# A change to a kernel

A Trainium2 kernel in Tile. Each change is traced through the code before it is run; then its result is given, and at the end why.

## The inputs

From the reference program:

~~~python
D_MODEL = 1024
BATCH = 1
SEQ = 1024
DEPTH = 1
SSM_D_INNER = D_MODEL
SSM_HEAD_DIM = 64
SSM_HEADS = SSM_D_INNER // SSM_HEAD_DIM
SSM_GROUPS = 4
SSM_STATE = 128
SSM_CONV = 4
SSM_CHUNK = 128
SSM_CONV_DIM = SSM_D_INNER + 2 * SSM_GROUPS * SSM_STATE
ATT_D = D_MODEL
ATT_HEAD_DIM = 64
ATT_HEADS = ATT_D // ATT_HEAD_DIM
ATT_BLOCK = 128
RMS_EPS = 1e-6
IN_SPLITS = (SSM_D_INNER, SSM_CONV_DIM, SSM_HEADS, ATT_D, ATT_D, ATT_D, ATT_HEADS, ATT_D, D_MODEL, D_MODEL)
IN_COLS = SSM_D_INNER + SSM_CONV_DIM + SSM_HEADS + 4 * ATT_D + ATT_HEADS + 2 * D_MODEL
kernel_name = 'hybrid_ssd_fox_gated_merge'
_drawn_inputs = setup_inputs
def setup_inputs(seed: int = 0) -> dict:
    key = jax.random.key(seed)
    ks = jax.random.split(key, 16)
    f32 = jnp.float32
    nl = DEPTH
    nrm = jax.random.normal
    x = nrm(ks[0], (BATCH, SEQ, D_MODEL), f32)
    pre_norm_g = 1.0 + 0.05 * nrm(ks[1], (nl, D_MODEL), f32)
    w_in = nrm(ks[2], (nl, D_MODEL, IN_COLS), f32) * D_MODEL ** -0.5
    conv_w = nrm(ks[3], (nl, SSM_CONV, SSM_CONV_DIM), f32) * SSM_CONV ** -0.5
    conv_b = 0.02 * nrm(ks[4], (nl, SSM_CONV_DIM), f32)
    dt0 = jnp.exp(jax.random.uniform(ks[5], (nl, SSM_HEADS), f32, minval=math.log(1e-3), maxval=math.log(1e-1)))
    dt_bias = dt0 + jnp.log(-jnp.expm1(-dt0))
    a_log = jnp.log(jax.random.uniform(ks[6], (nl, SSM_HEADS), f32, minval=1.0, maxval=16.0))
    d_skip = 1.0 + 0.1 * nrm(ks[7], (nl, SSM_HEADS), f32)
    ssm_norm_g = 1.0 + 0.05 * nrm(ks[8], (nl, SSM_D_INNER), f32)
    fgate_b = jax.random.uniform(ks[9], (nl, ATT_HEADS), f32, minval=1.0, maxval=4.0)
    w_branch_ssm = nrm(ks[10], (nl, SSM_D_INNER, D_MODEL), f32) * SSM_D_INNER ** -0.5
    w_branch_att = nrm(ks[11], (nl, ATT_D, D_MODEL), f32) * ATT_D ** -0.5
    w_out = nrm(ks[12], (nl, D_MODEL, D_MODEL), f32) * D_MODEL ** -0.5
    post_norm_g = 1.0 + 0.05 * nrm(ks[13], (nl, D_MODEL), f32)
    return {'x': x, 'pre_norm_g': pre_norm_g, 'w_in': w_in, 'conv_w': conv_w, 'conv_b': conv_b,
            'dt_bias': dt_bias, 'a_log': a_log, 'd_skip': d_skip, 'ssm_norm_g': ssm_norm_g,
            'fgate_b': fgate_b, 'w_branch_ssm': w_branch_ssm, 'w_branch_att': w_branch_att,
            'w_out': w_out, 'post_norm_g': post_norm_g}
def setup_inputs(seed=0):
    import zlib
    import numpy as np
    out = dict(_drawn_inputs(seed))
    spreads = {}
    factors = {'conv_b': 2.977}
    for name, (base, spread) in spreads.items():
        noise = np.random.default_rng([zlib.crc32(name.encode()), seed]).standard_normal(out[name].shape)
        drawn = base * np.exp(spread * noise) if base else spread * noise
        out[name] = __import__('jax').numpy.asarray(drawn.astype(out[name].dtype))
    for name, factor in factors.items():
        out[name] = (out[name] * factor).astype(out[name].dtype)
    return out
~~~

## The kernel

This version passes the check below. Parts that the changes do not touch are left out, as marked.

~~~python
import itertools
from contextlib import ExitStack
import concourse.bass as bass
from concourse import mybir
from concourse._compat import with_exitstack
from concourse.masks import make_identity
F32 = mybir.dt.float32
F32R = mybir.dt.float32r
BF16 = mybir.dt.bfloat16
AF = mybir.ActivationFunctionType
ALU = mybir.AluOpType
AX = mybir.AxisListType
PSUM = bass.MemoryType.PSUM
P = 128
T = 1024
D = 1024
NK = D // P
KH = NK // 2
NT = T // P
HALF = 512
NG = 4
HEADS = 16
EPS = 1e-6
NEG = -1.0e30
# ... lines 25 to 44 left out
def _interleave(main, main_cost, fill, fill_cost):
    done = [0.0, 0.0]
    gens = [main, fill]
    cost = [main_cost, max(fill_cost, 1e-9)]
    live = [True, True]
    while any(live):
        w = 0 if done[0] / cost[0] <= done[1] / cost[1] else 1
        if not live[w]:
            w = 1 - w
        try:
            done[w] += next(gens[w])
        except StopIteration:
            live[w] = False
            done[w] = 1e9
def _chain(*gens):
    for g in gens:
        yield from g
def _run(gen):
    for _ in gen:
        pass
def half(ch):
    return slice(ch * HALF, (ch + 1) * HALF)
@with_exitstack
def hybrid_layer(ctx: ExitStack, tc, a, out):
    nc = tc.nc
    const = ctx.enter_context(tc.tile_pool(name="const", bufs=1))
    gp = ctx.enter_context(tc.tile_pool(name="gp", bufs=4))
    ident = const.tile([P, P], F32, name="ident")
    make_identity(nc, ident)
    onesr = const.tile([P, P], F32R, name="onesr")
    ones = onesr.bitcast(F32)
    nc.vector.memset(ones, 1.0)
    tri = const.tile([P, P], F32, name="tri")
    nc.gpsimd.affine_select(tri, ones, [[1, P]], ALU.is_ge, 0.0, base=0, channel_multiplier=-1)
    stri = const.tile([P, P], F32, name="stri")
# ... lines 80 to 84 left out
    preg = cst[:, 80:88]
    ng = cst[:, 88:96]
    dsk = cst[:, 96:104]
    alog = cst[:, 104:120]
    bdf = cst[0:32, 120:121]
    epst = const.tile([P, 1], F32, name="epst")
    nc.vector.memset(epst, EPS)
    warm = const.tile([P, 1], F32, name="warm")
    nc.scalar.activation(warm, epst, AF.Sqrt)
# ... lines 94 to 100 stand in the diff
    gs_dram = tc.dram_tile([NK, P, T], F32, name="gs_dram")
    ga_dram = tc.dram_tile([NK, P, T], F32, name="ga_dram")
    qh_dram = tc.dram_tile([NK, P, T], F32, name="qh_dram")
    ql_dram = tc.dram_tile([NK, P, T], F32, name="ql_dram")
    kh_dram = tc.dram_tile([NK, P, T], F32, name="kh_dram")
    kl_dram = tc.dram_tile([NK, P, T], F32, name="kl_dram")
    v_dram = tc.dram_tile([NK, P, NT, P], F32, name="v_dram")
    ys_dram = tc.dram_tile([NK, P, T], F32, name="ys_dram")
    ya_dram = tc.dram_tile([NK, P, T], F32, name="ya_dram")
# ... lines 110 to 120 stand in the diff
    xp = phase_a.enter_context(tc.tile_pool(name="xp", bufs=1))
    XOPS = ("b11", "b21", "-b22", "t1", "-t2", "t3", "t4")
    xop = {
        n: tuple(xp.tile([P, KH, HALF], F32R, name=f"x{i}{part}") for part in "hl") for i, n in enumerate(XOPS)
    }
    def column_halves(key):
        if key[0] == "v":
            quad, j = divmod(key[1], 2)
            return [a["wv"][quad, h][:, :, j * P : (j + 1) * P] for h in range(2)]
        u = a["wu"][_UNIT[key]]
        return [u[:, 0:KH, :], u[:, KH:NK, :]]
    class Pair:
# ... lines 133 to 135 left out
        def load(self, names):
            for n in names:
                t = wp.tile([P, KH, P], F32, tag="raw", bufs=6, name="raw")
                nc.sync.dma_start(t, column_halves(self.keys[int(n[1]) - 1])[int(n[2]) - 1])
                self.raw[n] = t
# ... lines 141 to 146 left out
            t = wp.tile([P, KH, P], F32, tag="sum", bufs=2, name="sum")
# ... lines 148 to 181 left out
        def give(self, unit, ch, ps, s=None, how=None):
# ... lines 183 to 242 left out
        def through(self, pair):
            last = max(n for n, (p, _) in enumerate(self.steps) if p is pair)
            while self.at <= last:
                self.step()
                yield 2.75
    def tanh_gate(dram, i):
        t = {}
        def dst(ch):
            t[ch] = small()
            return t[ch]
        def post(ch):
            nc.scalar.activation(t[ch], t[ch], AF.Tanh, scale=0.5)
            nc.sync.dma_start(dram[i, :, half(ch)], t[ch])
        return dst, post
    def silu_gate(dram, i):
        t = {}
        def dst(ch):
            t[ch] = small()
            return t[ch]
        def post(ch):
            th = small()
            nc.scalar.activation(th, t[ch], AF.Tanh, scale=0.5)
            nc.vector.scalar_tensor_tensor(th, th, 1.0, t[ch], ALU.add, ALU.mult)
            nc.sync.dma_start(dram[i, :, half(ch)], th)
        return dst, post
    def parts(hdram, ldram, i, scale):
        t = {}
        def dst(ch):
            t[ch] = small()
            return t[ch]
        def post(ch):
            hi = small()
            nc.scalar.activation(hi.bitcast(F32R), t[ch], AF.Copy, scale=scale)
            nc.vector.scalar_tensor_tensor(t[ch].bitcast(F32R), t[ch], scale, hi, ALU.mult, ALU.subtract)
# ... lines 277 to 290 stand in the diff
        df = [prop.tile([32, HALF], F32, name=f"df{n}") for n in range(2)]
        def tiles_of(hf):
            tiles = []
            for j in range(4):
                t = hf * 4 + j
                xt = pro.tile([P, D], F32, tag="xt", bufs=4, name="xt")
                nc.sync.dma_start(xt, a["x"][t * P : (t + 1) * P, :])
                sqt = pro.tile([P, D], BF16, tag="sqt", bufs=1, name="sqt")
                nc.scalar.activation(sqt, xt, AF.Square, accum_out=ss[:, t : t + 1])
                nc.scalar.activation(rstd[:, t : t + 1], ss[:, t : t + 1], AF.Sqrt, bias=epst, scale=1.0 / D)
# ... lines 301 to 304 left out
        def turned(tiles, k):
            pt = prop.tile([P, HALF], F32, tag="pt", bufs=2, name="pt")
# ... lines 307 to 309 left out
        def put(name, j, src, sign=1.0):
# ... lines 311 to 316 left out
        tiles = tiles_of(0)
# ... lines 318 to 322 left out
        tiles = tiles_of(1)
        for j in range(KH):
            hi2 = []
            for k in (j, j + KH):
                pt = turned(tiles, k)
# ... lines 328 to 332 left out
            t1 = small()
            nc.vector.tensor_tensor(t1, b12, b11, ALU.subtract)
            put("t1", j, t1)
            t2 = small()
            nc.vector.tensor_tensor(t2, b22, t1, ALU.subtract)
            put("-t2", j, t2, -1.0)
            t3 = small()
            nc.vector.tensor_tensor(t3, b22, b12, ALU.subtract)
            put("t3", j, t3)
# ... lines 342 to 430 stand in the diff
                if "u" not in st:
                    st["u"] = sp.tile([P, T + 4], F32, tag="u", bufs=2, name="u")
                    nc.vector.memset(st["u"][:, 0:3], 0.0)
                return st["u"][:, 3 + ch * HALF : 3 + (ch + 1) * HALF]
            def chunk(ch):
                if name not in groups[g]:
                    tag = name[0:2] if name[0] == "x" else name
                    groups[g][name] = sp.tile([P, T], F32, tag=tag, bufs=2 if name[0] == "x" else 1, name=name)
                d = groups[g][name][:, half(ch)]
                u, o = st["u"], ch * HALF
                nc.scalar.activation(
                    d, u[:, o + 3 : o + 3 + HALF], AF.Identity, scale=cw[:, tile_idx, 3:4],
                    bias=cb[:, tile_idx : tile_idx + 1],
# ... lines 444 to 464 left out
                tr = pp.tile([P, HALF], F32, tag="tr", bufs=2, name="tr_v")
# ... lines 466 to 471 left out
        def ssd(g):
            xs, bt, ct = [groups[g][f"xs{j}"] for j in range(2)], groups[g]["bt"], groups[g]["ct"]
# ... lines 474 to 476 left out
            for c in range(NT):
                cs = slice(c * P, (c + 1) * P)
                csb = sp.tile([P, 4, P], F32, tag="csb", bufs=2, name="csb")
                nc.sync.dma_start(csb, cs_dram[hs, cs].unsqueeze(0).to_broadcast([P, 4, P]))
                tr = pp.tile([P, HALF], F32, tag="tr", bufs=2, name="tr")
                nc.tensor.transpose(tr[:, 0:P], xs[0][:, cs], ident)
                nc.tensor.transpose(tr[:, P : 2 * P], xs[1][:, cs], ident)
                xdt = sp.tile([P, 4, 64], F32, tag="xdt", bufs=2, name="xdt")
                nc.vector.tensor_tensor(
                    xdt, tr[:, 0 : 2 * P].rearrange("p (h d) -> p h d", h=4),
                    dtn[:, c, hs].unsqueeze(2).to_broadcast([P, 4, 64]), ALU.mult,
                )
                nc.tensor.matmul(tr[:, 3 * P :], bt[:, cs], ct[:, cs], start=True, stop=True)
                cbm = sp.tile([P, P], F32, tag="cbm", bufs=2, name="cbm")
# ... lines 491 to 501 stand in the diff
                    nc.scalar.activation(ce, csb, AF.Exp)
                    nc.gpsimd.tensor_tensor(ce, ce, ct[:, cs].unsqueeze(1).to_broadcast([P, 4, P]), ALU.mult)
                if c < NT - 1:
                    nc.tensor.transpose(tr[:, 2 * P : 3 * P], bt[:, cs], ident)
                    bn = sp.tile([P, P], F32, tag="bn", bufs=2, name="bn")
                    nc.scalar.activation(bn, tr[:, 2 * P : 3 * P], AF.Copy)
                    xe = sp.tile([P, 4, 64], F32, tag="xe", bufs=1, name="xe")
                    nc.gpsimd.tensor_tensor(
                        xe, xdt, tend[:, c, hs].unsqueeze(2).to_broadcast([P, 4, 64]), ALU.mult
                    )
                    st = pp.tile([P, 4, 64], F32, tag="st", bufs=1, name="st")
# ... lines 513 to 546 left out
        def gate_and_norm(g):
            xs = [groups[g][f"xs{j}"] for j in range(2)]
            for ch in range(2):
                sl = half(ch)
                sq = []
                for j in range(2):
                    z = small()
                    nc.sync.dma_start(z, zg_dram[2 * g + j, :, sl])
                    nc.vector.tensor_tensor(xs[j][:, sl], xs[j][:, sl], z, ALU.mult)
                    nc.scalar.activation(z, xs[j][:, sl], AF.Square)
                    sq.append(z)
                nc.vector.tensor_tensor(sq[0], sq[0], sq[1], ALU.add)
# ... lines 559 to 577 stand in the diff
        for g in range(NG):
            inputs.append((
                Pair((("b", g), ("c", g)), (conv(g, "bt", 8 + g), conv(g, "ct", 12 + g))),
                Pair(
                    (("x", 2 * g), ("x", 2 * g + 1)),
                    tuple(conv(g, f"xs{j}", 2 * g + j) for j in range(2)),
                ),
# ... lines 585 to 779 stand in the diff
            def evac(ch, sl, ps, i=i):
                msr = small("msr")
                nc.sync.dma_start(msr, ms_dram[i, :, sl])
                m = small("m")
                nc.sync.dma_start(m, ga_dram[i, :, sl])
                nc.vector.scalar_tensor_tensor(m, m, 1.0, ps, ALU.add, ALU.mult)
                nc.vector.tensor_tensor(m, m, msr, ALU.add)
# ... lines 787 to 794 stand in the diff
        wol = fp.tile([P, NK - 3, D], F32R, name="wol")
        for k in range(3, NK):
            raw = wq.tile([P, D], F32, tag="raw", name="raw")
            nc.sync.dma_start(raw, a["wo"][k * P : (k + 1) * P, :])
            nc.scalar.activation(woh[:, k - 3, :], raw, AF.Copy)
            nc.vector.tensor_tensor(wol[:, k - 3, :], raw, woh[:, k - 3, :], ALU.subtract)
            wo.append((woh[:, k - 3, :], wol[:, k - 3, :]))
        postg = fp.tile([P, D], F32, name="postg")
        nc.gpsimd.dma_start(postg, a["postg"])
        def out_mm(po, t, k, chs=(0, 1)):
            tsl = slice(t * P, (t + 1) * P)
            wh, wl = wo[k]
            for ch in chs:
                sl = half(ch)
# ... lines 809 to 816 left out
            sq = fp.tile([P, HALF], F32, tag="sq", bufs=2, name="sq")
# ... lines 818 to 885 left out
~~~

## The check

Each version is built for the chip and then run in the instruction-level simulator with its race detector on. The run must end, and the outputs must be finite and agree with the reference within bounds. A version can fail by a data race, a semaphore race, a deadlock, NaN or inf, wrong values, a read of memory that it has not written, or a refusal by the build. The simulator fills memory that was never written with NaN and refuses most reads of bytes that still belong to an earlier tile. Tile gives a tile its slot at its first write; tiles of one tag take their slots in the order in which the code first writes them, while other ready work may be reordered; a deadlock over slots is found when the kernel is built.

## Change 1, to the kernel above

~~~diff
--- before.py
+++ after.py
@@ -94,7 +94,10 @@
     eps4 = const.tile([P, 1], F32, name="eps4")
     nc.vector.memset(eps4, 4.0 * EPS)
     nc.vector.tensor_scalar(cst[:, 0:80], cst[:, 0:80], 0.5, None, ALU.mult)
-    f_dram = tc.dram_tile([HEADS, 2, T], F32, name="f_dram")
+    f_dram = tc.dram_tile([HEADS, T], F32, name="f_dram")
+    st_dram = tc.dram_tile([NK, 4, T], F32, name="st_dram")
+    r_dram = tc.dram_tile([NG, T], F32, name="r_dram")
+    rr_dram = tc.dram_tile([NG, T], F32, name="rr_dram")
     cs_dram = tc.dram_tile([HEADS, T], F32, name="cs_dram")
     zg_dram = tc.dram_tile([NK, P, T], F32, name="zg_dram")
     za_dram = tc.dram_tile([NK, P, T], F32, name="za_dram")
@@ -110,11 +113,7 @@
     ms_dram = tc.dram_tile([NK, P, T], F32, name="ms_dram")
     def small(name="th"):
         return gp.tile([P, HALF], F32, tag="th", name=name)
-    dtn = const.tile([P, NT, 32], F32, name="dtn")
-    da = const.tile([P, NT, HEADS], F32, name="da")
-    tend = const.tile([P, NT, HEADS], F32, name="tend")
-    cdec = const.tile([P, NT, HEADS], F32, name="cdec")
-    cscol = const.tile([P, NT, HEADS], F32, name="cscol")
+    nfcol = const.tile([P, NT, HEADS], F32, name="nfcol")
     phase_a = ExitStack()
     wp = phase_a.enter_context(tc.tile_pool(name="wp", bufs=1))
     pj = phase_a.enter_context(tc.tile_pool(name="pj", bufs=1, space=PSUM))
@@ -277,14 +276,11 @@
             nc.sync.dma_start(hdram[i, :, half(ch)], hi)
             nc.sync.dma_start(ldram[i, :, half(ch)], t[ch])
         return dst, post
-    df_scope = ExitStack()
-    dfp = df_scope.enter_context(tc.tile_pool(name="dfp", bufs=1, reuse_waits="tile"))
-    wdf = dfp.tile([P, NK, 32], F32, name="wdf")
-    nc.sync.dma_start(wdf, a["wdf"])
-    dft = dfp.tile([32, T], F32, name="dft")
-    with tc.tile_pool(name="pro", bufs=1, reuse_waits="tile") as pro, tc.tile_pool(
-        name="prop", bufs=1, space=PSUM, reuse_waits="tile"
+    with tc.tile_pool(name="pro", bufs=1, reuse_waits="tile", side="right") as pro, tc.tile_pool(
+        name="prop", bufs=1, space=PSUM, reuse_waits="tile", side="right"
     ) as prop:
+        wdf = pro.tile([P, NK, 32], F32, name="wdf")
+        nc.scalar.dma_start(wdf, a["wdf"])
         ss = pro.tile([P, NT], F32, name="ss")
         rstd = pro.tile([P, NT], F32, name="rstd")
         low = pro.tile([P, NK, HALF], F32, name="low")
@@ -342,89 +338,103 @@
             nc.vector.tensor_tensor(t2, t2, b21, ALU.subtract)
             put("t4", j, t2)
             put("-b22", j, b22, -1.0)
+        dft = [small("dft") for n in range(2)]
         for n in range(2):
-            nc.scalar.activation(dft[:, half(n)], df[n], AF.Identity, bias=bdf)
-    def dt_and_f(pool, pp):
-        fc = pool.tile([HEADS, T], F32, name="fc")
-        fr = pool.tile([HEADS, 2, T], F32, name="fr")
-        csr = pool.tile([HEADS, T], F32, name="csr")
-        u = pool.tile([P, NT, 32], F32, name="u")
-        zz = pool.tile([P, NT, 32], F32, name="zz")
-        z2 = pool.tile([P, NT, 32], F32, name="z2")
-        w_ea = pool.tile([P, 256 + HEADS], F32, name="w_ea")
-        w = w_ea[:, 0:256].rearrange("p (c h) -> p c h", c=NT)
-        ea = w_ea[:, 256:]
-        nc.vector.tensor_scalar(ea, alog, -1.0, None, ALU.mult)
-        pt = pp.tile([P, HALF], F32, tag="tr", bufs=2, name="pt_df")
-        for c in range(NT):
-            nc.tensor.transpose(pt[:, c * 32 : (c + 1) * 32], dft[:, c * P : (c + 1) * P], ident[0:32, 0:32])
-        nc.vector.tensor_copy(u, pt[:, 0 : NT * 32].rearrange("p (c h) -> p c h", c=NT))
-        nc.vector.scalar_tensor_tensor(w, u, -1.0, u, ALU.mult, ALU.max)
-        nc.scalar.activation(w_ea, w_ea, AF.Exp, scale=-1.0)
-        nc.vector.tensor_scalar(zz, w, 2.0, None, ALU.add)
-        nc.vector.reciprocal(zz, zz)
-        nc.vector.tensor_tensor(zz, zz, w, ALU.mult)
-        nc.vector.tensor_tensor(z2, zz, zz, ALU.mult)
-        nc.vector.tensor_scalar(w, z2, 1.0 / 17.0, 1.0 / 15.0, ALU.mult, ALU.add)
-        for n in (13, 11, 9, 7, 5, 3, 1):
-            nc.vector.tensor_tensor(w, w, z2, ALU.mult)
-            nc.vector.tensor_scalar(w, w, 1.0 / n, None, ALU.add)
-        nc.vector.tensor_tensor(w, w, zz, ALU.mult)
-        nc.vector.tensor_scalar(z2[:, :, 0:16], u[:, :, 0:16], 0.0, None, ALU.max)
-        nc.vector.tensor_scalar(z2[:, :, 16:32], u[:, :, 16:32], 0.0, None, ALU.min)
-        nc.vector.scalar_tensor_tensor(
-            dtn[:, :, 0:16], w[:, :, 0:16], 2.0, z2[:, :, 0:16], ALU.mult, ALU.add
-        )
-        nc.vector.scalar_tensor_tensor(
-            dtn[:, :, 16:32], w[:, :, 16:32], -2.0, z2[:, :, 16:32], ALU.mult, ALU.add
-        )
-        nc.vector.scalar_tensor_tensor(
-            da, dtn[:, :, 0:16], -1.0, ea.unsqueeze(1).to_broadcast([P, NT, HEADS]), ALU.mult, ALU.mult
-        )
-        daf = da.rearrange("p c h -> p (c h)")
-        pe_ = pp.tile([P, HALF], F32, tag="tr", bufs=2, name="pt_te")
-        nc.tensor.matmul(pe_[:, 0:P], stri, daf, start=True, stop=True)
-        nc.tensor.matmul(pe_[:, P : 2 * P], ones, daf, start=True, stop=True)
-        nc.tensor.matmul(pe_[:, 2 * P : 3 * P], tri, daf, start=True, stop=True)
-        nc.scalar.activation(tend, pe_[:, 0:P].rearrange("p (c h) -> p c h", c=NT), AF.Exp)
-        nc.scalar.activation(cdec, pe_[:, P : 2 * P].rearrange("p (c h) -> p c h", c=NT), AF.Exp)
-        nc.scalar.activation(cscol, pe_[:, 2 * P : 3 * P].rearrange("p (c h) -> p c h", c=NT), AF.Copy)
-        for ch in range(2):
-            pc = pp.tile([P, HALF], F32, tag="tr", bufs=2, name="pt_cs")
-            for j in range(4):
-                nc.tensor.matmul(pc[0:HEADS, j * P : (j + 1) * P], da[:, ch * 4 + j, :], tri, start=True, stop=True)
-            nc.scalar.activation(csr[:, half(ch)], pc[0:HEADS, :], AF.Copy)
-        nc.sync.dma_start(cs_dram, csr)
-        for ch in range(2):
-            pf = pp.tile([P, HALF], F32, tag="tr", bufs=2, name="pt_f")
-            for j in range(4):
-                c = ch * 4 + j
-                nc.tensor.matmul(
-                    pf[0:HEADS, j * P : (j + 1) * P], dtn[:, c, 16:32], tri, start=True, stop=True
+            nc.scalar.activation(dft[n][0:32, :], df[n], AF.Identity, bias=bdf)
+    with tc.tile_pool(name="ssm", bufs=1, reuse_waits="tile", side="right") as sp, tc.tile_pool(
+        name="ssmp", bufs=1, space=PSUM, reuse_waits="tile", side="right"
+    ) as pp:
+        dtn = sp.tile([P, NT, 32], F32, name="dtn")
+        da = sp.tile([P, NT, HEADS], F32, name="da")
+        tend = sp.tile([P, NT, HEADS], F32, name="tend")
+        cdec = sp.tile([P, NT, HEADS], F32, name="cdec")
+        cscol = sp.tile([P, NT, HEADS], F32, name="cscol")
+        groups = [{} for _ in range(NG)]
+        def dt_and_f(pool):
+            def rows(tag, bufs):
+                t = pool.tile([P, 4, P], F32, tag=tag, bufs=bufs, name="rows")
+                return t.rearrange("p a b -> p (a b)")[0:HEADS, :]
+            pair = [
+                pool.tile([P, 4, P], F32, tag="csb", bufs=2, name="t").rearrange("p a b -> p (a b)") for _ in range(2)
+            ]
+            u, zz, z2, w = (
+                pair[n][:, o : o + 256].rearrange("p (c h) -> p c h", c=NT) for n in range(2) for o in (0, 256)
+            )
+            ea = pool.tile([P, HEADS], F32, name="ea")
+            nc.scalar.activation(ea, alog, AF.Exp)
+            pt = pp.tile([P, HALF], F32, tag="tr", bufs=2, name="pt_df")
+            for c in range(NT):
+                nc.tensor.transpose(
+                    pt[:, c * 32 : (c + 1) * 32], dft[c // 4][0:32, (c % 4) * P : (c % 4 + 1) * P], ident[0:32, 0:32]
                 )
-            for j in range(4):
-                c = ch * 4 + j
-                if c == 0:
-                    nc.vector.tensor_copy(fc[:, 0:P], pf[0:HEADS, 0:P])
-                else:
-                    nc.vector.tensor_scalar(
-                        fc[:, c * P : (c + 1) * P], pf[0:HEADS, j * P : (j + 1) * P],
-                        fc[:, c * P - 1 : c * P], None, ALU.add,
+            nc.vector.tensor_copy(u, pt[:, 0 : NT * 32].rearrange("p (c h) -> p c h", c=NT))
+            yield 1.0
+            nc.vector.scalar_tensor_tensor(w, u, -1.0, u, ALU.mult, ALU.max)
+            nc.scalar.activation(w, w, AF.Exp, scale=-1.0)
+            nc.vector.tensor_scalar(zz, w, 2.0, None, ALU.add)
+            nc.vector.reciprocal(zz, zz)
+            nc.vector.tensor_tensor(zz, zz, w, ALU.mult)
+            nc.vector.tensor_tensor(z2, zz, zz, ALU.mult)
+            yield 3.0
+            nc.vector.tensor_scalar(w, z2, 1.0 / 17.0, 1.0 / 15.0, ALU.mult, ALU.add)
+            for n in (13, 11, 9, 7, 5, 3, 1):
+                nc.vector.tensor_tensor(w, w, z2, ALU.mult)
+                nc.vector.tensor_scalar(w, w, 1.0 / n, None, ALU.add)
+            nc.vector.tensor_tensor(w, w, zz, ALU.mult)
+            yield 3.0
+            nc.vector.tensor_scalar(z2[:, :, 0:16], u[:, :, 0:16], 0.0, None, ALU.max)
+            nc.vector.tensor_scalar(z2[:, :, 16:32], u[:, :, 16:32], 0.0, None, ALU.min)
+            nc.vector.scalar_tensor_tensor(
+                dtn[:, :, 0:16], w[:, :, 0:16], 2.0, z2[:, :, 0:16], ALU.mult, ALU.add
+            )
+            nc.vector.scalar_tensor_tensor(
+                dtn[:, :, 16:32], w[:, :, 16:32], -2.0, z2[:, :, 16:32], ALU.mult, ALU.add
+            )
+            nc.vector.scalar_tensor_tensor(
+                da, dtn[:, :, 0:16], -1.0, ea.unsqueeze(1).to_broadcast([P, NT, HEADS]), ALU.mult, ALU.mult
+            )
+            yield 3.0
+            daf = da.rearrange("p c h -> p (c h)")
+            pe_ = pp.tile([P, HALF], F32, tag="tr", bufs=2, name="pt_te")
+            nc.tensor.matmul(pe_[:, 0:P], stri, daf, start=True, stop=True)
+            nc.tensor.matmul(pe_[:, P : 2 * P], ones, daf, start=True, stop=True)
+            nc.tensor.matmul(pe_[:, 2 * P : 3 * P], tri, daf, start=True, stop=True)
+            nc.scalar.activation(tend, pe_[:, 0:P].rearrange("p (c h) -> p c h", c=NT), AF.Exp)
+            nc.scalar.activation(cdec, pe_[:, P : 2 * P].rearrange("p (c h) -> p c h", c=NT), AF.Exp)
+            nc.scalar.activation(cscol, pe_[:, 2 * P : 3 * P].rearrange("p (c h) -> p c h", c=NT), AF.Copy)
+            for ch in range(2):
+                csr = rows("m4", 2)
+                pc = pp.tile([P, HALF], F32, tag="tr", bufs=2, name="pt_cs")
+                for j in range(4):
+                    nc.tensor.matmul(pc[0:HEADS, j * P : (j + 1) * P], da[:, ch * 4 + j, :], tri, start=True, stop=True)
+                nc.scalar.activation(csr, pc[0:HEADS, :], AF.Copy)
+                nc.sync.dma_start(cs_dram[:, half(ch)], csr)
+                yield 3.0
+            fc = [rows("ce", 1), rows("csb", 2)]
+            for ch in range(2):
+                pf = pp.tile([P, HALF], F32, tag="tr", bufs=2, name="pt_f")
+                for j in range(4):
+                    c = ch * 4 + j
+                    nc.tensor.matmul(
+                        pf[0:HEADS, j * P : (j + 1) * P], dtn[:, c, 16:32], tri, start=True, stop=True
                     )
-        nc.vector.tensor_scalar(fr[:, 0, :].bitcast(F32R), fc, -1.0, None, ALU.mult)
-        nc.vector.scalar_tensor_tensor(
-            fr[:, 1, :].bitcast(F32R), fc, -1.0, fr[:, 0, :], ALU.mult, ALU.subtract
-        )
-        nc.sync.dma_start(f_dram, fr)
-    with tc.tile_pool(name="dtp", bufs=1, reuse_waits="tile") as dtp, tc.tile_pool(
-        name="dtpp", bufs=1, space=PSUM, reuse_waits="tile"
-    ) as dtpp:
-        dt_and_f(dtp, dtpp)
-    df_scope.close()
-    with tc.tile_pool(name="ssm", bufs=1, reuse_waits="tile") as sp, tc.tile_pool(
-        name="ssmp", bufs=1, space=PSUM, reuse_waits="tile"
-    ) as pp:
-        groups = [{} for _ in range(NG)]
+                for j in range(4):
+                    c = ch * 4 + j
+                    o, w = fc[ch][:, j * P : (j + 1) * P], pf[0:HEADS, j * P : (j + 1) * P]
+                    if c == 0:
+                        nc.vector.tensor_scalar(o, w, -1.0, None, ALU.mult)
+                    else:
+                        before = fc[(c - 1) // 4][:, (c - 1) % 4 * P + P - 1 : (c - 1) % 4 * P + P]
+                        nc.vector.tensor_scalar(o, w, -1.0, before, ALU.mult, ALU.add)
+                nc.sync.dma_start(f_dram[:, half(ch)], fc[ch])
+                yield 3.0
+            pt = pp.tile([P, HALF], F32, tag="tr", bufs=2, name="pt_nf")
+            for c in range(NT):
+                nc.tensor.transpose(
+                    pt[:, c * HEADS : (c + 1) * HEADS], fc[c // 4][:, c % 4 * P : c % 4 * P + P], ident[0:HEADS, 0:HEADS]
+                )
+            nc.scalar.activation(nfcol, pt[:, 0 : NT * HEADS].rearrange("p (c h) -> p c h", c=NT), AF.Copy)
+            yield 1.0
         def conv(g, name, tile_idx):
             st = {"have": set()}
             def dst(ch):
@@ -491,11 +501,10 @@
                 nc.vector.tensor_tensor(cbm, tr[:, 3 * P :], tri, ALU.mult)
                 m4 = sp.tile([P, 4, P], F32, tag="m4", bufs=2, name="m4")
                 for h in range(4):
-                    nc.vector.tensor_scalar(
-                        m4[:, h, :], csb[:, h, :], cscol[:, c, 4 * g + h : 4 * g + h + 1], 0.0,
-                        ALU.subtract, ALU.min,
+                    nc.scalar.activation(
+                        m4[:, h, :], csb[:, h, :], AF.Relu, scale=-1.0, bias=cscol[:, c, 4 * g + h : 4 * g + h + 1]
                     )
-                nc.scalar.activation(m4, m4, AF.Exp)
+                nc.scalar.activation(m4, m4, AF.Exp, scale=-1.0)
                 nc.vector.tensor_tensor(m4, m4, cbm.unsqueeze(1).to_broadcast([P, 4, P]), ALU.mult)
                 if c > 0:
                     ce = sp.tile([P, 4, P], F32, tag="ce", bufs=1, name="ce")
@@ -559,19 +568,31 @@
                 sqp = wp.tile([P, 2, KH, P], F32R, tag="wop", bufs=4, name="sqp").rearrange("p a b c -> p a (b c)")
                 nc.scalar.activation(sqp[:, 0, :], sq[0], AF.Copy)
                 nc.vector.tensor_tensor(sqp[:, 1, :], sq[0], sqp[:, 0, :], ALU.subtract)
+                yield 2.0
                 pv = pp.tile([P, HALF], F32, tag="tr", bufs=2, name="pv")
                 for j in range(2):
                     nc.tensor.matmul(pv, onesr, sqp[:, j, :], start=(j == 0), stop=(j == 1))
-                r = sq[1]
-                nc.scalar.activation(r, pv, AF.Sqrt, bias=eps4, scale=1.0 / 256.0)
-                nc.vector.reciprocal(r, r)
+                row = sq[1][0:1, :]
+                nc.scalar.activation(row, pv[0:1, :], AF.Identity, bias=eps4[0:1, :], scale=1.0 / 256.0)
+                nc.sync.dma_start(r_dram[g : g + 1, sl], row)
+            rc = sp.tile([P, NT], F32, tag="rc", bufs=1, name="rc")
+            nc.sync.dma_start(rc, r_dram[g].rearrange("(b p) -> p b", p=P))
+            yield 2.0
+            nc.scalar.activation(rc, rc, AF.Sqrt)
+            nc.vector.reciprocal(rc, rc)
+            nc.sync.dma_start(rr_dram[g].rearrange("(b p) -> p b", p=P), rc)
+            yield 2.0
+            for ch in range(2):
+                sl = half(ch)
+                r = small()
+                nc.sync.dma_start(r, rr_dram[g : g + 1, sl].to_broadcast([P, HALF]))
                 for j in range(2):
                     i = 2 * g + j
-                    y = sq[0] if j else small()
                     nc.vector.scalar_tensor_tensor(
-                        y, xs[j][:, sl], ng[:, i : i + 1], r, ALU.mult, ALU.mult
+                        xs[j][:, sl], xs[j][:, sl], ng[:, i : i + 1], r, ALU.mult, ALU.mult
                     )
-                    nc.sync.dma_start(ys_dram[i, :, sl], y)
+                    nc.sync.dma_start(ys_dram[i, :, sl], xs[j][:, sl])
+                yield 1.0
         def both(kind, i, handler):
             return Pair(((kind, 2 * i), (kind, 2 * i + 1)), (handler(2 * i), handler(2 * i + 1)))
         inputs, fills = [], []
@@ -585,195 +606,178 @@
             ))
             fills.append([
                 both("z", g, lambda i: silu_gate(zg_dram, i)),
-                both("gs", g, lambda i: tanh_gate(gs_dram, i)),
-                both("v", g, values),
                 both("q", g, lambda i: parts(qh_dram, ql_dram, i, 0.125)),
                 both("k", g, lambda i: parts(kh_dram, kl_dram, i, 1.0)),
-                both("ga", g, lambda i: tanh_gate(ga_dram, i)),
-                both("za", g, lambda i: silu_gate(za_dram, i)),
+                both("v", g, values),
             ])
-        stream = Stream([p for g in range(NG) for p in (*inputs[g], *fills[g])])
+        late = [both("za", g, lambda i: silu_gate(za_dram, i)) for g in range(4)]
+        late += [both("gs", g, lambda i: tanh_gate(gs_dram, i)) for g in range(4)]
+        late += [both("ga", g, lambda i: tanh_gate(ga_dram, i)) for g in range(4)]
+        order = [p for g in range(NG) for p in (inputs[g][0], fills[g][0], inputs[g][1], *fills[g][1:])]
+        stream = Stream(order + late)
+        norm = dt_and_f(sp)
+        next(norm)
+        _run(stream.through(inputs[0][0]))
         for g in range(NG):
+            _interleave(norm, 10.0, stream.through(fills[g][0]), 2 * 19.25)
             _run(stream.through(inputs[g][1]))
-            _run(stream.through(fills[g][0]))
-            rest = 7 * (len(fills[g]) - (2 if g == NG - 1 else 1))
-            _interleave(ssd(g), 24.0, stream.through(fills[g][-2 if g == NG - 1 else -1]), 2.75 * rest)
-            gate_and_norm(g)
-        _run(stream.through(fills[-1][-1]))
-    phase_a.close()
-    wq = ctx.enter_context(tc.tile_pool(name="wq", bufs=2))
-    pmm = ctx.enter_context(tc.tile_pool(name="pmm", bufs=2, space=PSUM))
-    def load_split(src, shape):
-        raw = wq.tile(shape, F32, tag="raw", name="raw")
-        nc.sync.dma_start(raw, src)
-        wh = wq.tile(shape, F32R, tag="wh", bufs=3, name="wh")
-        nc.scalar.activation(wh, raw, AF.Copy)
-        wl = wq.tile(shape, F32R, tag="wl", bufs=3, name="wl")
-        nc.vector.tensor_tensor(wl, raw, wh, ALU.subtract)
-        return wh, wl
-    def product(src, xh, xl, evac):
-        wh, wl = load_split(src, [P, NK, P])
-        for ch in range(2):
-            sl = half(ch)
-            ps = pmm.tile([P, HALF], F32, tag="mm", name="ps_in")
-            for k in range(NK):
-                nc.tensor.matmul(ps, wh[:, k, :], xh[k][:, sl], start=(k == 0), stop=False)
-                nc.tensor.matmul(ps, wh[:, k, :], xl[k][:, sl], start=False, stop=False)
-                nc.tensor.matmul(ps, wl[:, k, :], xh[k][:, sl], start=False, stop=(k == NK - 1))
-            evac(ch, sl, ps)
-            yield 5.2
-    def split_rows(pool, dram, name):
-        yh = [pool.tile([P, T], F32R, name=f"{name}h{i}") for i in range(NK)]
-        yl = [pool.tile([P, T], F32R, name=f"{name}l{i}") for i in range(NK)]
-        for i in range(NK):
-            raw = wq.tile([P, T], F32, tag="raw", name="raw_y")
-            nc.sync.dma_start(raw, dram[i])
-            nc.scalar.activation(yh[i], raw, AF.Copy)
-            nc.vector.tensor_tensor(yl[i], raw, yh[i], ALU.subtract)
-        return yh, yl
-    brs = ExitStack()
-    bs = brs.enter_context(tc.tile_pool(name="brs", bufs=1, reuse_waits="tile", side="right"))
-    ysh, ysl = split_rows(bs, ys_dram, "ys")
-    def ssm_product(i):
-        def evac(ch, sl, ps):
-            g = small()
-            nc.sync.dma_start(g, gs_dram[i, :, sl])
-            nc.vector.scalar_tensor_tensor(g, g, 1.0, ps, ALU.add, ALU.mult)
-            nc.sync.dma_start(ms_dram[i, :, sl], g)
-        return product(a["wbs"][i], ysh, ysl, evac)
-    with tc.tile_pool(name="att", bufs=1, reuse_waits="tile") as ap, tc.tile_pool(
-        name="attp", bufs=1, space=PSUM, reuse_waits="tile"
+            _interleave(ssd(g), 24.0, stream.through(fills[g][3]), 3 * 19.25)
+            norm = gate_and_norm(g)
+        _interleave(norm, 10.0, stream.through(late[0]), 19.25)
+    with tc.tile_pool(name="att", bufs=1, reuse_waits="tile", side="right") as ap, tc.tile_pool(
+        name="attp", bufs=1, space=PSUM, reuse_waits="tile", side="right"
     ) as pp:
-        sets = []
-        for ch, n in ((0, 0), (0, 1), (1, 0)):
-            s = {
-                name: [ap.tile([P, HALF], F32R, name=f"{name}{e}_{ch}{n}") for e in range(2)]
-                for name in ("qa", "ka", "qb", "kb")
-            }
-            nc.vector.memset(s["qb"][1][0:64, :].bitcast(F32), 0.0)
-            nc.gpsimd.memset(s["kb"][1][0:64, :].bitcast(F32), 0.0)
-            nc.vector.memset(s["qb"][0][64:66, :].bitcast(F32), 1.0)
-            nc.vector.memset(s["qb"][1][0:2, :].bitcast(F32), 1.0)
-            sets.append(s)
-        identb = ap.tile([P, P], BF16, name="identb")
-        nc.vector.tensor_copy(identb, ident)
-        maskb = ap.tile([P, P], BF16, name="maskb")
-        mtmp = small("mtmp")
-        nc.vector.tensor_scalar(mtmp[:, 0:P], stri, 0.0, None, ALU.mult)
-        nc.gpsimd.affine_select(
-            mtmp[:, 0:P], mtmp[:, 0:P], [[-1, P]], ALU.is_ge, NEG, base=0, channel_multiplier=1
-        )
-        nc.vector.tensor_copy(maskb, mtmp[:, 0:P])
-        def operands(hp, ch):
-            return sets[hp % 2] if ch == 0 else sets[2]
-        def load(hp, ch):
-            s = operands(hp, ch)
-            sl = half(ch)
+        nmr = ap.tile([P, T], F32R, name="nmr")
+        nc.vector.memset(nmr.bitcast(F32), 0.0)
+        def att_heads(hp):
+            qk = {}
+            for n, dram in (("qh", qh_dram), ("kh", kh_dram), ("ql", ql_dram), ("kl", kl_dram)):
+                qk[n] = ap.tile([P, T], F32R, tag=n, name=n)
+                nc.sync.dma_start(qk[n].bitcast(F32), dram[hp])
+            fb = []
             for e in range(2):
-                r = slice(64 * e, 64 * e + 64)
-                o = slice(64 * (1 - e), 64 * (1 - e) + 64)
-                r0 = 64 * (1 - e)
-                nc.sync.dma_start(s["ka"][e][r, :].bitcast(F32), kh_dram[hp, r, sl])
-                nc.sync.dma_start(s["ka"][e][o, :].bitcast(F32), kh_dram[hp, r, sl])
-                nc.sync.dma_start(s["kb"][e][r, :].bitcast(F32), kl_dram[hp, r, sl])
-                nc.sync.dma_start(s["kb"][e][r0 : r0 + 2, :].bitcast(F32), f_dram[2 * hp + e, :, sl])
-                nc.sync.dma_start(s["qa"][e][r, :].bitcast(F32), qh_dram[hp, r, sl])
-                nc.sync.dma_start(s["qa"][e][o, :].bitcast(F32), ql_dram[hp, r, sl])
-                nc.sync.dma_start(s["qb"][e][r, :].bitcast(F32), qh_dram[hp, r, sl])
-        vs = {}
-        def load_v(hp):
-            vs[hp] = ap.tile([P, NT, P], F32, tag="v", bufs=2, name="v")
-            nc.sync.dma_start(vs[hp], v_dram[hp])
-        def att_heads(hp):
-            v = vs.pop(hp)
-            av = None
+                fb.append(ap.tile([P, T], F32, tag="w", bufs=2, name="fb"))
+                nc.sync.dma_start(fb[e], f_dram[2 * hp + e : 2 * hp + e + 1, :].to_broadcast([P, T]))
+            stat = ap.tile([P, 2, 2, NT], F32R, tag="stat", bufs=2, name="stat")
+            statf = stat.bitcast(F32)
+            rows = [slice(64 * e, 64 * e + 64) for e in range(2)]
             for i in range(NT - 1, -1, -1):
-                isl = slice(i % 4 * P, (i % 4 + 1) * P)
-                q = operands(hp, i // 4)
+                isl = slice(i * P, (i + 1) * P)
                 n = (i + 1) * P
-                spans = [(0, n)] if n <= HALF else [(0, HALF), (HALF, n)]
-                pts = []
+                mx = ap.tile([P, 2], F32, tag="mx", bufs=4, name="mx")
+                sf = [ap.tile([P, T], F32, tag="p", bufs=4, name="sf") for e in range(2)]
                 for e in range(2):
-                    kk = slice(0, 66) if e == 0 else slice(0, 128)
-                    nm = ap.tile([P, 3], F32, tag="nm", bufs=4, name="nm")
-                    sm = ap.tile([P, 2], F32, tag="sm", bufs=4, name="sm")
-                    ss_ = []
-                    for j, (c0, c1) in enumerate(spans):
-                        s = pp.tile([P, HALF], F32, tag="s", bufs=3, name="s")
-                        ss_.append(s)
-                        w = c1 - c0
-                        last = c1 == n
-                        k = operands(hp, j)
-                        nc.tensor.matmul(s[:, 0:w], q["qa"][e][:, isl], k["ka"][e][:, 0:w], start=True, stop=False)
+                    nc.gpsimd.affine_select(
+                        fb[e][:, isl], fb[e][:, isl], [[-1, P]], ALU.is_ge, NEG, base=0, channel_multiplier=1
+                    )
+                for c0 in range(0, n, HALF):
+                    c1 = min(c0 + HALF, n)
+                    w = c1 - c0
+                    s = [pp.tile([P, HALF], F32, tag="s", bufs=3, name="s") for e in range(2)]
+                    for m, (x, y) in enumerate((("qh", "kh"), ("qh", "kl"), ("ql", "kh"))):
+                        for e in range(2):
+                            nc.tensor.matmul(
+                                s[e][:, 0:w], qk[x][rows[e], isl], qk[y][rows[e], c0:c1],
+                                start=(m == 0), stop=(m == 2),
+                            )
+                    for e in range(2):
+                        nc.vector.tensor_tensor_reduce(
+                            sf[e][:, c0:c1], s[e][:, 0:w], fb[e][:, c0:c1], 1.0,
+                            -3.0e38 if c0 == 0 else mx[:, e : e + 1], ALU.add, ALU.max, mx[:, e : e + 1],
+                        )
+                nc.vector.tensor_scalar(stat[:, 0, :, i], mx, -1.0, None, ALU.mult)
+                sm = ap.tile([P, 2], F32, tag="sm", bufs=4, name="sm")
+                for e in range(2):
+                    nc.scalar.activation(
+                        sf[e][:, 0:n], sf[e][:, 0:n], AF.Exp, bias=statf[:, 0, e, i : i + 1],
+                        accum_out=sm[:, e : e + 1],
+                    )
+                nc.vector.tensor_scalar(sm, sm, 2.0, None, ALU.mult)
+                nc.vector.reciprocal(statf[:, 1, :, i], sm)
+                yield 0.3 + 0.18 * (i + 1)
+            tp = pp.tile([P, HALF], F32, tag="s", bufs=3, name="tp")
+            nc.tensor.transpose(tp[0:32, 0:P], statf.rearrange("p a e i -> p (a e i)"), ident)
+            st = ap.tile([32, P], F32, tag="st", bufs=2, name="st")
+            nc.scalar.activation(st, tp[0:32, 0:P], AF.Copy)
+            nc.sync.dma_start(st_dram[hp].rearrange("a (i p) -> (a i) p", p=P), st)
+            for e in range(2):
+                nc.sync.dma_start(nmr[64 * e : 64 * e + 1, :].bitcast(F32), st_dram[hp, e : e + 1, :])
+            v = ap.tile([P, NT, P], F32, tag="w", bufs=2, name="v")
+            nc.sync.dma_start(v, v_dram[hp])
+            rb = ap.tile([P, T], F32, tag="w", bufs=2, name="rb")
+            for e in range(2):
+                nc.sync.dma_start(rb[rows[e], :], st_dram[hp, 2 + e : 3 + e, :].to_broadcast([64, T]))
+            yield 7.0
+            for h in range(2):
+                av = pp.tile([P, HALF], F32, tag="av", bufs=1, name="av")
+                last = 4 * h + 3
+                for b in range(last + 1):
+                    bsl = slice(b * P, (b + 1) * P)
+                    q0 = max(b * P, h * HALF)
+                    q1 = (h + 1) * HALF
+                    w = q1 - q0
+                    s = [pp.tile([P, HALF], F32, tag="s", bufs=3, name="sT") for e in range(2)]
+                    for m, (x, y) in enumerate((("kh", "qh"), ("kl", "qh"), ("kh", "ql"))):
+                        for e in range(2):
+                            nc.tensor.matmul(
+                                s[e][:, 0:w], qk[x][rows[e], bsl], qk[y][rows[e], q0:q1], start=(m == 0), stop=False
+                            )
+                    for e in range(2):
+                        nc.tensor.matmul(s[e][:, 0:w], onesr[rows[e], :], nmr[rows[e], q0:q1], start=False, stop=True)
+                    pt = ap.tile([P, T], F32, tag="p", bufs=4, name="pt").rearrange("p (e q) -> p e q", e=2)
+                    for e in range(2):
+                        nc.scalar.activation(
+                            pt[:, e, 0:w], s[e][:, 0:w], AF.Exp, bias=nfcol[:, b, 2 * hp + e : 2 * hp + e + 1]
+                        )
+                    if b >= 4 * h:
+                        nc.gpsimd.affine_select(
+                            pt[:, :, 0:P], pt[:, :, 0:P], [[0, 2], [1, P]], ALU.is_ge, 0.0, base=0,
+                            channel_multiplier=-1,
+                        )
+                    for e in range(2):
                         nc.tensor.matmul(
-                            s[:, 0:w], q["qb"][e][kk, isl], k["kb"][e][kk, 0:w], start=False, stop=not last
+                            av[rows[e], q0 - h * HALF : HALF], v[:, b, rows[e]], pt[:, e, 0:w],
+                            start=(b == 0), stop=(b == last), skip_group_check=True,
                         )
-                        if last:
-                            nc.tensor.matmul(s[:, w - P : w], identb, maskb, start=False, stop=True)
-                        nc.vector.tensor_reduce(nm[:, j : j + 1], s[:, 0:w], AX.X, ALU.max, negate=True)
-                    if len(spans) == 2:
-                        nc.vector.tensor_tensor(nm[:, 2:3], nm[:, 0:1], nm[:, 1:2], ALU.min)
-                    bias = nm[:, 2:3] if len(spans) == 2 else nm[:, 0:1]
-                    p = ap.tile([P, NT, P], F32, tag="p", bufs=3, name="p")
-                    pf = p.rearrange("p b q -> p (b q)")[:, 0:n]
-                    for j, (c0, c1) in enumerate(spans):
-                        nc.scalar.activation(
-                            pf[:, c0:c1], ss_[j][:, 0 : c1 - c0], AF.Exp, bias=bias, accum_out=sm[:, j : j + 1]
-                        )
-                    if len(spans) == 2:
-                        nc.vector.tensor_tensor(sm[:, 0:1], sm[:, 0:1], sm[:, 1:2], ALU.add)
-                    sm = sm[:, 0:1]
-                    nc.vector.reciprocal(sm, sm)
-                    nc.gpsimd.tensor_scalar(pf, pf, sm, 0.5, ALU.mult, ALU.mult)
-                    hp_pts = []
-                    for b0 in range(0, i + 1, 4):
-                        nb = min(4, i + 1 - b0)
-                        tp = pp.tile([P, 4, P], F32, tag="t", bufs=2, name="tp")
-                        for b in range(nb):
-                            nc.tensor.transpose(tp[:, b, :], p[:, b0 + b, :], ident)
-                        pt = ap.tile([P, 4, P], F32, tag="pt", bufs=6, name="pt")
-                        if (e + b0 // 4) % 2 == 0:
-                            nc.vector.tensor_copy(pt[:, 0:nb, :], tp[:, 0:nb, :])
-                        else:
-                            nc.scalar.activation(pt[:, 0:nb, :], tp[:, 0:nb, :], AF.Copy)
-                        hp_pts.append(pt)
-                    pts.append(hp_pts)
-                if i % 4 == 3:
-                    av = pp.tile([P, HALF], F32, tag="av", bufs=1, name="av")
-                asl = slice((i % 4) * P, (i % 4 + 1) * P)
-                for b in range(i + 1):
-                    for e in range(2):
-                        h0 = e * 64
-                        nc.tensor.matmul(
-                            av[e * 64 : e * 64 + 64, asl], v[:, b, h0 : h0 + 64], pts[e][b // 4][:, b % 4, :],
-                            start=(b == 0), stop=(b == i),
-                        )
-                if i % 4 == 0:
-                    sl = half(i // 4)
-                    z = small()
-                    nc.sync.dma_start(z, za_dram[hp, :, sl])
-                    nc.vector.tensor_tensor(z, av, z, ALU.mult)
-                    nc.sync.dma_start(ya_dram[hp, :, sl], z)
-                yield 0.6 * (i + 1)
-        load_v(0)
-        load(0, 1)
-        load(0, 0)
-        for hp in range(NK):
-            if hp < NK - 1:
-                load_v(hp + 1)
-                load(hp + 1, 0)
-            heads = att_heads(hp)
-            fill = ssm_product(hp) if hp < 6 else iter(())
-            _interleave(itertools.islice(heads, 4), 15.6, itertools.islice(fill, 1), 5.2)
-            if hp < NK - 1:
-                load(hp + 1, 1)
-            _interleave(heads, 6.0, fill, 5.2)
-    _run(ssm_product(6))
-    with tc.tile_pool(name="brb", bufs=1, reuse_waits="tile") as bp:
-        yh, yl = split_rows(bp, ya_dram, "ya")
-        _run(ssm_product(7))
+                    yield 0.2 + 1.8 * w / HALF
+                sl = half(h)
+                z = small()
+                nc.sync.dma_start(z, za_dram[hp, :, sl])
+                nc.gpsimd.tensor_tensor(z, z, rb[:, sl], ALU.mult)
+                nc.vector.tensor_tensor(z, av, z, ALU.mult)
+                nc.sync.dma_start(ya_dram[hp, :, sl], z)
+        _interleave(_chain(*(att_heads(hp) for hp in range(NK - 1))), 7 * 38.0, stream.through(late[-1]), 11 * 19.25)
+        phase_a.close()
+        wq = ctx.enter_context(tc.tile_pool(name="wq", bufs=2))
+        pmm = ctx.enter_context(tc.tile_pool(name="pmm", bufs=2, space=PSUM))
+        def load_split(src, shape):
+            raw = wq.tile(shape, F32, tag="raw", name="raw")
+            nc.sync.dma_start(raw, src)
+            wh = wq.tile(shape, F32R, tag="wh", bufs=3, name="wh")
+            nc.scalar.activation(wh, raw, AF.Copy)
+            wl = wq.tile(shape, F32R, tag="wl", bufs=3, name="wl")
+            nc.vector.tensor_tensor(wl, raw, wh, ALU.subtract)
+            return wh, wl
+        def product(src, xh, xl, evac):
+            wh, wl = load_split(src, [P, NK, P])
+            for ch in range(2):
+                sl = half(ch)
+                ps = pmm.tile([P, HALF], F32, tag="mm", name="ps_in")
+                for k in range(NK):
+                    nc.tensor.matmul(ps, wh[:, k, :], xh[k][:, sl], start=(k == 0), stop=False)
+                    nc.tensor.matmul(ps, wh[:, k, :], xl[k][:, sl], start=False, stop=False)
+                    nc.tensor.matmul(ps, wl[:, k, :], xh[k][:, sl], start=False, stop=(k == NK - 1))
+                evac(ch, sl, ps)
+                yield 5.2
+        def split_rows(pool, dram, name):
+            yh = [pool.tile([P, T], F32R, name=f"{name}h{i}") for i in range(NK)]
+            yl = [pool.tile([P, T], F32R, name=f"{name}l{i}") for i in range(NK)]
+            def go():
+                for i in range(NK):
+                    raw = wq.tile([P, T], F32, tag="raw", name="raw_y")
+                    nc.sync.dma_start(raw, dram[i])
+                    nc.scalar.activation(yh[i], raw, AF.Copy)
+                    nc.vector.tensor_tensor(yl[i], raw, yh[i], ALU.subtract)
+                    yield 1.2
+            return yh, yl, go()
+        brs = ExitStack()
+        bs = brs.enter_context(tc.tile_pool(name="brs", bufs=1, reuse_waits="tile"))
+        ysh, ysl, go = split_rows(bs, ys_dram, "ys")
+        def ssm_product(i):
+            def evac(ch, sl, ps):
+                g = small()
+                nc.sync.dma_start(g, gs_dram[i, :, sl])
+                nc.vector.scalar_tensor_tensor(g, g, 1.0, ps, ALU.add, ALU.mult)
+                nc.sync.dma_start(ms_dram[i, :, sl], g)
+            return product(a["wbs"][i], ysh, ysl, evac)
+        _interleave(att_heads(NK - 1), 30.0, _chain(go, ssm_product(0)), 30.0)
+    for i in range(1, 6):
+        _run(ssm_product(i))
+    with tc.tile_pool(name="brb", bufs=1, reuse_waits="tile", side="right") as bp:
+        yh, yl, go = split_rows(bp, ya_dram, "ya")
+        _interleave(_chain(*(ssm_product(i) for i in (6, 7))), 21.0, go, 10.0)
         brs.close()
-        big = ctx.enter_context(tc.tile_pool(name="big", bufs=1, reuse_waits="tile", side="right"))
+        big = ctx.enter_context(tc.tile_pool(name="big", bufs=1, reuse_waits="tile"))
         mh = big.tile([P, NK, T], F32R, name="mh")
         ml = big.tile([P, NK, T], F32R, name="ml")
         for i in range(NK):
@@ -787,8 +791,8 @@
                 nc.scalar.activation(mh[:, i, sl], m, AF.Copy)
                 nc.vector.tensor_tensor(ml[:, i, sl], m, mh[:, i, sl], ALU.subtract)
             _run(product(a["wba"][i], yh, yl, evac))
-    with tc.tile_pool(name="fin", bufs=1, reuse_waits="tile") as fp, tc.tile_pool(
-        name="finp", bufs=6, space=PSUM, reuse_waits="tile"
+    with tc.tile_pool(name="fin", bufs=1, reuse_waits="tile", side="right") as fp, tc.tile_pool(
+        name="finp", bufs=6, space=PSUM, reuse_waits="tile", side="right"
     ) as pp:
         wo = [load_split(a["wo"][k * P : (k + 1) * P, :], [P, D]) for k in range(3)]
         woh = fp.tile([P, NK - 3, D], F32R, name="woh")
~~~

### Trace

1. The hunks in order.
   - Hunk 1: `f_dram` becomes `[HEADS, T]`; `st_dram`, `r_dram`, `rr_dram` are new.
   - Hunk 2: `dtn, da, tend, cdec, cscol` leave `const`; `nfcol` enters it.
   - Hunk 3: `dfp` goes; `wdf` moves into `pro`, on the right side, loaded through the scalar queue.
   - Hunk 4: `dft` becomes two `small` tiles; `dt_and_f` becomes a generator over tags `csb`, `m4`, `ce`, `tr`.
   - Hunk 5: `m4` is formed by Relu and Exp on ScalarE.
   - Hunk 6: `gate_and_norm` becomes a generator whose root goes through `r_dram` and `rr_dram`.
   - Hunk 7: new stream order; attention is rewritten in two passes; pools change sides.
   - Hunk 8: `fin`, `finp` move right.

2. `dt_and_f` slots. `pair` takes both `csb` slots: `u, zz` in the first, `z2, w` in the second, each 256 of 512 columns. `rows("m4", 2)` is used twice. `fc = [rows("ce", 1), rows("csb", 2)]` asks for a third `csb`. Could that wait for ever? The last reads of `u` and `z2` are the `dtn` lines, two yields earlier, and they need nothing from `fc`, so a slot comes free. `ssd(0)`'s own `csb` comes after `_interleave(norm, ...)` has drained the generator.

3. Is the value of F right? For c = 0, o = -w; for c = 4, `before` is `fc[0][:, 511:512]`, so o = -w + before, the negated running sum. `f_dram` and `nfcol` both hold -F. `ea` was exp(-(-alog)) and is now exp(alog), the same number. `dft[c // 4][0:32, ...]` reads just the 32 rows written, and both tiles are last read before the first `yield`, ahead of any stream step.

4. `m4`: Relu(-csb + cscol), then Exp with scale -1, is exp(min(csb - cscol, 0)), as before. Scale and bias come before the function, which the Trainium skill gives for ScalarE as func(scale * in + bias).

5. `gate_and_norm`. `row` = pv/256 + 4 eps on partition 0. Both halves go to `r_dram[g]` before `rc` reads it as `(b p) -> p b`, [128, 8]. After Sqrt and reciprocal it returns through the same mapping, and `r` broadcasts it. The DRAM tiles carry the dependences. The 4-byte pattern is slow: the Trainium skill's DMA page says a non-contiguous last dim makes one descriptor per element, 1024 here, far below 65,535.

6. Does the in-place write to `xs` collide with the next group? `xs` has tag "xs", two slots. `norm(g)` runs beside `inputs[g+1][0]` and `fills[g+1][0]`, and only then `_run(stream.through(inputs[g][1]))` asks for new `xs` tiles. The interleave drains `norm` first, so the DMAs to `ys_dram` precede those allocations in code.

7. Can tag "th" (four slots) lock up now that `norm` runs beside the stream? Within `gate_and_norm` only `z0`, `z1` need two slots together; `r` needs one and releases it without another. With costs 10 against 38.5, `norm` makes its first z pair at stream step 0 and its second after 3 steps, still inside the seven steps of the b/c convolution pair, which writes `u` through `dst`. Its `r` tiles fall near steps 12 and 13, in the z pair; each frees after two multiplies. For the last group, against `late[0]` alone (19.25), the second z pair comes after 2 steps of a silu pair. A lock needs three gate tiles live there, all waiting on later steps. How `give` calls `dst` is left out, so this remains a residual risk. `sqp` in "wop" is freed by `pv` matmuls, which need only a "tr" slot.

8. Attention, first pass. `fb[e]` is -F broadcast. For i = 7 the mask hits block 7; for i = 6 block 6, with n = 896, so the masked block 7 is outside the span; at i = 0, n = 128. Keep is p - j >= 0, row q and column k: causal. `mx[:, e]` starts at -3.0e38 when c0 = 0 and chains for c0 = 512. One input is PSUM and one SBUF, legal for VectorE. `stat` is complete after eight trips: columns a*16 + e*8 + i, all 32 written before the transpose.

9. Bank use. `s[0]` uses partitions 0-63 of the array and `s[1]` 64-127, a row-tile pair that may run together. The Trainium skill's PSUM page forbids two row tiles writing one bank at once. Each `s` is its own [P, 512] F32 tile, a full bank, and every matmul into `s[e]`, the `onesr` one included, uses `rows[e]`. Three slots with two live: the next `s[0]` takes the third, the next `s[1]` waits on a reader already emitted.

10. Transfer. `st_dram[hp]` as `(a i) p` is 32 rows of 128; as `[4, T]`, rows 0-1 are the negated maxima, rows 2-3 1/(2 sum). `nmr` is zeroed once and only partitions 0 and 64 are rewritten, so K = 64 of ones adds exactly that row. The F32R rounding of the maximum happens in `stat`, which feeds both passes, so it cancels.

11. Second pass. Scores are k by q, plus -max_q, plus bias -F_k. For h = 0: b = 0, w = 512; b = 3, w = 128. For h = 1: b = 0, q0 = 512, w = 512; b = 7, w = 128. `start=(b == 0)` therefore covers all 512 columns of `av`, and later narrow matmuls accumulate. The two e outputs occupy quadrants 0-1 and 2-3, so one start does not clear the other's bits. The diagonal mask keeps j - p >= 0, right for the transposed layout.

12. Could Exp overflow before that mask? Future keys in the diagonal block exceed the row maximum by at most about 127 gate steps. With a bias near 1 and unit projections a step averages about 0.4, so roughly 50, plus 10 to 15 for spread and scores. That is under 88; the large finite values are replaced by 0.0.

13. Tag "w" order: fb0, fb1, v, rb; both `fb` are finished by the end of pass one. Tag "p" has four slots, `sf` two at a time, `pt` one. PSUM: three "s" and one "av".

14. Does each `za_dram[hp]` exist before it is read? `late[0]` gives 0 and 1. A head costs about 34.5 of 266; head 2 reads near 0.34, when the stream has passed pair 3 of 11, and `late[1]` ended at 0.09. Head 4 reads near 0.6, and `late[2]` ended at 0.18; head 6 follows `late[3]`. q, k and v all finish in the ssm scope. `gs_dram` precedes `ssm_product`, `ga_dram` the final product.

15. Pools. `att` is about 45 KiB: 4 + 16 + 8 + 16 and small tiles. `xp` is 14 × 8 = 112 KiB, `gp` 8. `wp` is partly unseen, so a total cannot be formed. `phase_a.close()` frees the left stack top, then `wq`, `brs` and later `big` go there; `att`, `brb`, `fin` are on the right, each closed in order.

16. Weighing. No printed line gives a certain fault. The riskiest new access is the repeated accumulation into `av` with shrinking columns, closed by `q0 = max(b * P, h * HALF)`, full width at b = 0. What remains is the unseen live count of "th", space, and the form of `tensor_tensor_reduce`. The forecast is a pass.

Verdict before the run: it passes the check (chance of passing: 71 in 100).

### Result

The version passed the check. It also gave the right result on a Trainium2 chip.

## Why change 1 passed

A near version deadlocked:

~~~text
DeadlockException: Deadlock detected!
Tile u_2043 (needed by I-2044, InstMemset from kernel.py::440) is waiting for a slot of tag 'u' (without tag= or offset=, a tile's tag is its name) of pool 'ssm' (bufs=2); all of that tag's slots are held by u_1852, u_1934.
Tile csr_626 (needed by I-979, InstActivation from kernel.py::407) is waiting for a slot of tag 'xs' of pool 'ssm' (bufs=2); all of that tag's slots are held by xs0_672, xs1_792.
Tile pt_f_1008 (needed by I-1009, InstMatmult from kernel.py::414) is waiting for a slot of tag 'tr' of pool 'ssmp' (bufs=2); all of that tag's slots are held by pt_cs_1001, pt_cs_974.
[cut]
~~~

From that version to this one (the hunks that bear on the fault; 2 others are left out):

~~~diff
--- before.py
+++ after.py
@@ -352,6 +352,7 @@
         groups = [{} for _ in range(NG)]
         def dt_and_f(pool):
-            fc = pool.tile([P, T], F32, tag="xs", bufs=2, name="fc")[0:HEADS, :]
-            csr = pool.tile([P, T], F32, tag="xs", bufs=2, name="csr")[0:HEADS, :]
+            def rows(tag, bufs):
+                t = pool.tile([P, 4, P], F32, tag=tag, bufs=bufs, name="rows")
+                return t.rearrange("p a b -> p (a b)")[0:HEADS, :]
             pair = [
                 pool.tile([P, 4, P], F32, tag="csb", bufs=2, name="t").rearrange("p a b -> p (a b)") for _ in range(2)
@@ -402,10 +404,12 @@
             nc.scalar.activation(cscol, pe_[:, 2 * P : 3 * P].rearrange("p (c h) -> p c h", c=NT), AF.Copy)
             for ch in range(2):
+                csr = rows("m4", 2)
                 pc = pp.tile([P, HALF], F32, tag="tr", bufs=2, name="pt_cs")
                 for j in range(4):
                     nc.tensor.matmul(pc[0:HEADS, j * P : (j + 1) * P], da[:, ch * 4 + j, :], tri, start=True, stop=True)
-                nc.scalar.activation(csr[:, half(ch)], pc[0:HEADS, :], AF.Copy)
+                nc.scalar.activation(csr, pc[0:HEADS, :], AF.Copy)
+                nc.sync.dma_start(cs_dram[:, half(ch)], csr)
                 yield 3.0
-            nc.sync.dma_start(cs_dram, csr)
+            fc = [rows("ce", 1), rows("csb", 2)]
             for ch in range(2):
                 pf = pp.tile([P, HALF], F32, tag="tr", bufs=2, name="pt_f")
@@ -611,9 +614,12 @@
         late += [both("gs", g, lambda i: tanh_gate(gs_dram, i)) for g in range(4)]
         late += [both("ga", g, lambda i: tanh_gate(ga_dram, i)) for g in range(4)]
-        stream = Stream([p for g in range(NG) for p in (*inputs[g], *fills[g])] + late)
+        order = [p for g in range(NG) for p in (inputs[g][0], fills[g][0], inputs[g][1], *fills[g][1:])]
+        stream = Stream(order + late)
+        norm = dt_and_f(sp)
+        next(norm)
         _run(stream.through(inputs[0][0]))
-        norm = dt_and_f(sp)
         for g in range(NG):
             _interleave(norm, 10.0, stream.through(fills[g][0]), 2 * 19.25)
+            _run(stream.through(inputs[g][1]))
             _interleave(ssd(g), 24.0, stream.through(fills[g][3]), 3 * 19.25)
             norm = gate_and_norm(g)
~~~

The easiest place to break was the scratch of `dt_and_f`, a generator interleaved with the projection stream in the "ssm" pool. In the near version `csr` and `fc` shared tag "xs" (bufs=2) with the x convolution outputs. The list given to its `Stream` put `inputs[0][1]` ahead of `fills[0][0]`, so `_interleave(norm, ...)` ran the x pair beside `norm`. `xs0_672` and `xs1_792` were written first and took both slots.

The message says `csr_626` waits on those two. They are held until `ssd(0)` and `gate_and_norm(0)` have read them, and `ssd(0)` needs `cs_dram`, which is filled from `csr`: a cycle. `pt_f_1008` is likely downstream: both "tr" slots are held by the `pt_cs` tiles, whose reader writes `csr`. The wait of `u_2043` is likely a consequence too.

Here `csr = rows("m4", 2)` and `fc = [rows("ce", 1), rows("csb", 2)]` use tags that, in the printed lines outside `dt_and_f`, only `ssd` shares, and `ssd(0)` starts after the interleave has drained `norm`. The new `order` and `_run(stream.through(inputs[g][1]))` also put the x pair after `norm`. Either edit alone was not run.

The rule comes from the check's statement, and the message bears it out: a tile gets its slot at first write, not at `tile()`.

The trace in hindsight. The forecast was right. Steps 2 and 6 decided it: the `dt_and_f` scratch is drained before `ssd(0)`, and new `xs` tiles come after `norm`. Step 2 named the "m4" and "ce" tiles but did not say that their slots are free at that point, and step 16 named the `av` accumulation as riskiest, whereas the near version broke on slots.

Step 2 is false in "The last reads of `u` and `z2` are the `dtn` lines, two yields earlier": `u` is last read by the max and min lines that fill `z2`, and three yields lie between the `dtn` lines and `fc =` (one after `da`, two in the `csr` loop). The slot still frees.

Step 7 rested on the unseen `give`, step 12 on an estimate, step 15 on an unseen `wp`. The pass settles the "th", space and `tensor_tensor_reduce` doubts.

To carry over. When scratch of an interleaved generator shares a pool tag with tiles made by the other generator, list the first writes in the interleaved order and check that no holder's release depends on the tile that waits.
